# A change to a kernel

A Trainium2 kernel in raw Bass. Each change is traced through the code before it is run; then its result is given, and at the end why.

## The inputs

From the reference program:

~~~python
D_MODEL = 1024
BATCH = 1
SEQ = 256
DEPTH = 2
N_MIXERS = 4
GRID_W = 64
CONV_K = 5
NORM_EPS = 1e-6
GDN_HEADS = 8
GDN_DK = 128
GDN_DV = 128
GDN_CHUNK = 64
GDN_QK = GDN_HEADS * GDN_DK
GDN_V = GDN_HEADS * GDN_DV
GDN_CONV_CH = 2 * GDN_QK + GDN_V
GDN_IN = GDN_CONV_CH + GDN_V + 4 * GDN_HEADS
SSD_INNER = 2 * D_MODEL
SSD_HEADDIM = 64
SSD_HEADS = SSD_INNER // SSD_HEADDIM
SSD_GROUPS = 4
SSD_STATE = 128
SSD_CHUNK = 64
SSD_BC = SSD_GROUPS * SSD_STATE
SSD_CONV_CH = SSD_INNER + 2 * SSD_BC
SSD_IN = SSD_INNER + SSD_CONV_CH + 2 * SSD_HEADS
SWA_HEADS = 16
SWA_KV_HEADS = 4
SWA_HEADDIM = 64
SWA_WINDOW = 128
SWA_IN = (SWA_HEADS + 2 * SWA_KV_HEADS) * SWA_HEADDIM
SWA_OUT = SWA_HEADS * SWA_HEADDIM
ROPE_THETA = 10000.0
NA_HEADS = 16
NA_HEADDIM = 64
NA_ROWS = 8
NA_COLS = 16
NA_WIDTH = NA_HEADS * NA_HEADDIM
NA_IN = 3 * NA_WIDTH
PEER_HEADS = 8
PEER_NKEYS = 128
PEER_EXPERTS = PEER_NKEYS * PEER_NKEYS
PEER_QDIM = 256
PEER_HALF = PEER_QDIM // 2
PEER_TOPK = 16
~~~

The reference program's inputs, by name, type and shape:

~~~text
x: float32 [1, 256, 1024]
norm_mix: float32 [2, 1024]
norm_ffn: float32 [2, 1024]
norm_final: float32 [1024]
gdn_w_in: float32 [1, 1024, 4128]
gdn_conv: float32 [1, 5, 3072]
gdn_a_log: float32 [1, 2, 8]
gdn_dt_bias: float32 [1, 2, 8]
gdn_norm: float32 [1, 128]
gdn_w_out: float32 [1, 1024, 1024]
ssd_w_in: float32 [1, 1024, 5184]
ssd_conv: float32 [1, 5, 3072]
ssd_conv_b: float32 [1, 3072]
ssd_a_log: float32 [1, 2, 32]
ssd_dt_bias: float32 [1, 2, 32]
ssd_d: float32 [1, 32]
ssd_norm: float32 [1, 2048]
ssd_w_out: float32 [1, 2048, 1024]
swa_w_in: float32 [0, 1024, 1536]
swa_sink: float32 [0, 16]
swa_w_out: float32 [0, 1024, 1024]
na_w_in: float32 [0, 1024, 3072]
na_rpb: float32 [0, 16, 15, 31]
na_w_out: float32 [0, 1024, 1024]
peer_w_q: float32 [2, 1024, 2048]
peer_keys: float32 [2, 8, 2, 128, 128]
peer_u: float32 [2, 16384, 1024]
peer_v: float32 [2, 16384, 1024]
~~~

## The kernel

This version passes the check below. Parts that the changes do not touch are left out, as marked.

~~~python
from contextlib import ExitStack
import numpy as np
import concourse.bass as bass
from concourse import mybir
F32 = mybir.dt.float32
F32R = mybir.dt.float32r
F16 = mybir.dt.float16
U32 = mybir.dt.uint32
ALU = mybir.AluOpType
ACT = mybir.ActivationFunctionType
AX = mybir.AxisListType
P = 128
D = 1024
KD = D // P
T = 256
NT = T // P
# ... lines 17 to 27 left out
SR = SH // SG
# ... lines 29 to 33 left out
PH = 8
HP = 2 * PH
TOPK = 16
NEG = -3.0e38
RING = 4
SPLIT = 4
EARLY = 56
GATE_SCALE = 2.0 ** 15
# ... lines 42 to 47 stand in the diff
    levels = [(i // (1 << level)) ^ 1 == j // (1 << level) for level in range(LEVELS)]
    return [np.stack([np.asarray(r, np.float32) for r in m], axis=1) for m in (rows, levels)]
C_EYE, C_UPI, C_LOI, C_ONE, C_IOTA, C_ALL = range(6)
def weight_stream(a):
    order = []
    order += [(("gq", m), a["gdn_qkv"][m]) for m in range(GC)]
    for hf in range(2):
        order += [(("gz", hf, k), a["gdn_z"][hf, k]) for k in range(KD // 2)]
    order += [(("go", k), a["gdn_out"][k]) for k in range(GH)]
    tables = []
    def peer(lyr):
        run = [(("pq", lyr, m), a["peer_wq"][lyr, m]) for m in range(HP)]
# ... lines 60 to 62 left out
    order += [(("sx", m), a["ssd_xbc"][xbc_tile(m)]) for m in range(SC)]
    for nb in range(SG):
        order += [(("sz", nb, k), a["ssd_z"][nb, k]) for k in range(KD // 2)]
# ... lines 66 to 68 left out
def hybrid_encoder(nc, a, out):
    order, at, tables = weight_stream(a)
    ctx = ExitStack()
    with ctx:
        def sb(name, shape, dt=F32):
            return ctx.enter_context(nc.sbuf_tensor(name, shape, dt))
        def sem(name):
            return ctx.enter_context(nc.semaphore(name))
        PS = [ctx.enter_context(nc.psum_tensor(f"bank{i}", [P, 512], F32)) for i in range(8)]
        def cutter(tensor, size):
# ... lines 79 to 90 left out
            take.at = at_column
# ... lines 92 to 94 left out
        def flat(v, names):
            return v.rearrange(f"p {names} -> p ({names})")
        def turned(i):
            return 0 if i % 2 else 4
        x_sb = sb("x_sb", [P, NT, D])
        hT = [sb("hT_" + s, [P, KD, T], F32R) for s in ("hi", "lo")]
        ring = sb("ring", [P, RING, D])
        w_part = [sb("w_" + s, [P, SPLIT, D // 2], F32R) for s in ("hi", "lo")]
        p_ag = [sb("p_ag_" + s, [P, 2, T], F32R) for s in ("hi", "lo")]
        const = sb("const", [P, C_ALL, P])
        arena = sb("arena", [P, P * T])
# ... lines 106 to 108 left out
        h_tok = arena[:, 14336:14336 + NT * D].rearrange("p (t d) -> p t d", t=NT)
        h_junk = arena[:, 18432:18432 + D]
        last_gain = ring[:, 0, :]
        ident = const[:, C_EYE, :]
# ... lines 113 to 117 left out
        norm_w = tiny(4, KD)
        n_ss = tiny(2, NT)
        n_ms, n_root, n_inv, n_new, n_rstd, n_idle = (tiny(NT) for _ in range(6))
# ... lines 121 to 128 left out
        g_wg = take(KD, 4 * GH)
        g_gain = take(1, P)
        g_wgs = [p[:, 0, :].rearrange("p (k c) -> p k c", k=KD) for p in p_ag]
        g_lg = take(T)
        take = cutter(arena, P * T)
# ... lines 134 to 141 left out
        g_acc = flat(g_Y, "s d")[:, 0:4 * T].rearrange("p (s w) -> p s w", s=4)
        g_E = g_feat[:, 2 * GH:3 * GH, :]
        g_Er = flat(g_Y[:, 0:2 * GH, :], "s d").rearrange("p (h t) -> p h t", h=GH)
# ... lines 145 to 172 left out
        s_wg = take(KD, 2 * SH)
        s_wgs = [flat(p[:, :, :], "s t").rearrange("p (k c) -> p k c", k=KD) for p in p_ag]
# ... lines 175 to 180 left out
        take = cutter(arena, P * T)
# ... lines 182 to 192 left out
        take = cutter(arena, P * T)
        take(EARLY * T)
        p_qT = take(HP, T)
        p_s = take(NT, HP, P)
        p_cand = take(NT * PH, TOPK * TOPK)
        p_kT = flat(p_cand, "h k")[:, 0:HP * P].rearrange("p (h k) -> p h k", h=HP)
        p_hot = flat(p_qT, "h t").rearrange("p (h k) -> p h k", h=NT * PH)
        p_top = take(NT, HP, TOPK)
        p_idx = take(NT, HP, TOPK, dt=U32)
        p_idxf = take(NT, HP, TOPK)
# ... lines 203 to 208 left out
        p_gate = take(NT * PH, TOPK)
        p_live = 3 * NT * PH * TOPK
        p_live_end = take.at[0]
        p_map = arena[:, :].rearrange("p (i t) -> p i t", i=P)
# ... lines 213 to 218 stand in the diff
        s_row = flat(p_ag[0][:, :, :], "s t")
        mask = flat(p_ag[1][:, :, :], "s t")
        x_loaded, small_loaded, gain_loaded = [sem(f"x{t}_loaded") for t in range(NT)], sem("small_loaded"), sem("gain_loaded")
        root_primed = sem("root_primed")
        const_loaded = sem("const_loaded")
        last_gain_loaded = sem("last_gain_loaded")
        landed = [sem(f"unit_landed{i}") for i in range(RING)]
        hi_ready, lo_ready = sem("hi_ready"), sem("lo_ready")
        half_used = sem("half_used")
        dve_chain = sem("dve_chain")
        n_sq, n_mean, n_rooted, n_h, n_hTps, n_hT = (sem("n_" + s) for s in (
# ... lines 230 to 235 stand in the diff
            "g_tokps g_toksb g_sqsum g_mean g_root g_qk g_backps g_backsb g_bc g_minus g_E g_kq g_Ah g_A g_P g_mask g_Yps g_Y "
            "g_Zps g_TT g_eye g_XT g_Xps g_X g_kS g_U0 g_vn0 g_S1ps g_S1 g_RQ g_v1 g_int g_U1 g_vn1 g_Ops g_O g_osum g_omean g_oroot g_gz g_og "
            "s_gate_ps s_gateb s_gexp s_yg s_zs s_centred s_conved s_silued s_gact s_da s_cum s_cumsb s_nac s_tokps s_toksb s_skip "
            "s_cbps s_cb s_bc s_floor s_logdt masked s_zraw s_e s_sum s_m s_yps s_y s_ss s_mean s_root "
            "p_q p_sps p_s p_ex p_exd p_key p_Tps p_Tsb p_hot p_hotS p_hotB p_dist p_mapps p_mul p_gelu p_gated p_ag_hi p_ag "
            "finished stored").split()}
# ... lines 242 to 244 left out
        def _(sp):
            for t in range(NT):
                sp.dma_start(x_sb[:, t, :], a["x"][:, t, :]).then_inc(x_loaded[t], 16)
# ... lines 248 to 270 left out
            sp.wait_ge(half_used, 2 * len(order))
            sp.dma_start(last_gain, a["norm_final"].partition_broadcast(P)).then_inc(last_gain_loaded, 16)
            for t in range(NT):
                sp.wait_ge(SEM["finished"], t + 1)
                sp.dma_start(out[:, t, :], x_sb[:, t, :]).then_inc(SEM["stored"], 16)
            sp.wait_ge(SEM["stored"], 16 * NT)
        @block.tensor
        def _(pe):
            def mm(o, w, r, first=True, last=True):
                return pe.matmul(o, w, r, start=first, stop=last)
# ... lines 281 to 284 left out
            def half(n, hf, it=0, step=0):
                pe.wait_ge(lo_ready, it * step + (2 * n + hf + 1))
                return (2 * n + hf) % SPLIT
            def turn_h(i):
                for e in range(KEEP_WARM if i else 3):
                    if i:
                        mm(PS[3][:, :], hT[0][:, 0, 0:P], hT[0][:, 0:2, :])
# ... lines 292 to 307 stand in the diff
                        k = 2 * q + kk
                        s = half(at[(*name, q)], kk)
                        for t in range(NT):
                            last = part_mm(PS[bank + t][:, :], lambda p: hT[p][:, k, t * P:(t + 1) * P],
                                           lambda p: w_part[p][:, s, :], k == 0, k == KD - 1)
                        last.then_inc(half_used, 1)
            def columns(o, n, it=0, step=0, fresh=None):
                for hf in range(2):
                    s = half(n, hf, it, step)
                    for kk in range(KD // 2):
                        k = KD // 2 * hf + kk
                        await_h(fresh, k)
                        last = part_mm(o, lambda p: w_part[p][:, s, kk * P:(kk + 1) * P],
                                       lambda p: hT[p][:, k, :], k == 0, k == KD - 1)
                    last.then_inc(half_used, 1)
            def rows_of(n, src, first, last_one, it=0, step=0):
                for hf in range(2):
                    s = half(n, hf, it, step)
                    for t in range(NT):
                        last = part_mm(PS[4 + 2 * t + hf][:, :], lambda p: src(p, t),
                                       lambda p: w_part[p][:, s, :], first, last_one)
                    last.then_inc(half_used, 1)
            def by_channel(name, bank, fresh=None):
                columns(PS[bank][:, 0:T], at[name], fresh=fresh)
            def out_row(name, k, tiles):
                rows_of(at[(name, k)], lambda p, t: hT[p][:, k % KD, t * P:(t + 1) * P], k == 0, k == tiles - 1)
            def spread_row(bank, h):
                mm(bank[:, :], pick[:, h:h + 1].to_broadcast([P, P]), s_row[:, :], True, False)
                both = mask[:, 0:4 * P].rearrange("p (d o i) -> p d o i", d=2, o=2)[:, :, 0:1, :].to_broadcast([P, 2, NT, P])
                return mm(bank[:, :].rearrange("p (d c i) -> p d c i", d=2, c=NT), mask[:, 3 * P:4 * P], both, False, True)
            def gate_logits(wg, n):
                for k in range(KD):
                    last = part_mm(PS[3][0:n, 0:T], lambda p: wg[p][:, k, :], lambda p: hT[p][:, k, :], k == 0, k == KD - 1)
                return last
            def turn_logits(lg, n):
                for t in range(NT):
                    last = pe.transpose(PS[3][:, T + t * n:T + (t + 1) * n], lg[0:n, t * P:(t + 1) * P], ident[0:n, 0:n])
                return last
            def gdn():
                def turn_tok(gi):
# ... lines 348 to 350 left out
                    for t in range(NT):
                        for e in range(2):
                            last = pe.transpose(PS[4 + gi % 3][:, (2 * t + e) * P:(2 * t + e + 1) * P],
                                                g_feat[:, 2 * gi + e, t * P:(t + 1) * P], ident)
# ... lines 355 to 364 left out
                for m in range(GC):
                    if m >= CONV_BANKS:
                        pe.wait_ge(SEM["g_conved"], m - CONV_BANKS + 1)
                    by_channel(("gq", m), m % CONV_BANKS, None if m else 0)
# ... lines 369 to 385 left out
                for gi in range(GH):
# ... lines 387 to 389 left out
                    for e in range(2):
                        for t in range(NT):
                            last = pe.transpose(PS[2 + gi % 4][:, (2 * e + t) * P:(2 * e + t + 1) * P],
                                                g_tok[:, t, 2 * gi + e, :], ident)
# ... lines 394 to 417 left out
                def x_step(n):
# ... lines 419 to 422 left out
                    for e in range(4):
                        last = pe.transpose(PS[4 + n % 2][:, e * P:(e + 1) * P], g_XT[:, 4 * b + e, :], ident)
# ... lines 425 to 506 left out
            def ssd():
                def turn_tok(gi):
# ... lines 509 to 511 left out
                    for t in range(NT):
                        for e in range(2):
                            last = pe.transpose(PS[4 + gi % 2][:, (2 * t + e) * P:(2 * t + e + 1) * P],
                                                s_feat[:, 2 * gi + e, t * P:(t + 1) * P], ident)
# ... lines 516 to 541 left out
                for m in range(SC):
                    if m >= CONV_BANKS:
                        pe.wait_ge(SEM["s_conved"], m - CONV_BANKS + 1)
                    by_channel(("sx", m), m % CONV_BANKS, None if m else 2)
# ... lines 546 to 561 left out
                def spread(h):
# ... lines 563 to 566 left out
                    for st in range(NT):
                        o = PS[2 * (h % 2) + st][:, 0:3 * P]
                        mm(o, pick[:, h:h + 1].to_broadcast([P, P]), s_row[:, st * P:(st + 3) * P], True, False)
# ... lines 570 to 582 left out
                def gate_half(h):
                    nb, q, kk = h // SR, h // 2 % (KD // 2), h % 2
                    k = 2 * q + kk
                    if k == 0:
                        pe.wait_ge(SEM["s_zraw" if nb else "s_cb"], 2 * nb if nb else SG)
                    s = half(at[("sz", nb, q)], kk)
                    for t in range(NT):
                        last = part_mm(PS[6 + t][:, :], lambda p: hT[p][:, k, t * P:(t + 1) * P],
                                       lambda p: w_part[p][:, s, :], k == 0, k == KD - 1)
                    last.then_inc(half_used, 1)
# ... lines 593 to 609 left out
                def turn_y(gi):
# ... lines 611 to 613 left out
                    for kk in range(2):
                        for t in range(NT):
                            k = 2 * gi + kk
                            last = pe.transpose(PS[gi % 4][:, (2 * kk + t) * P:(2 * kk + t + 1) * P],
                                                s_y[:, t, k * P:(k + 1) * P], ident)
# ... lines 619 to 623 left out
                for k in range(SX):
                    if k % 2 == 0:
                        pe.wait_ge(oT_lo, 4 + k // 2 + 1)
                    out_row("so", k, SX)
                    if k == 1:
                        turn_y(2)
# ... lines 630 to 641 stand in the diff
                    if g >= 4:
# ... lines 643 to 649 stand in the diff
                    pe.wait_ge(SEM["p_gated"], it * tiles + ((P - EARLY) * lyr + i - EARLY - 1))
                elif tiles or i >= 2:
                    pe.wait_ge(SEM["p_gelu"], it * tiles + (P * lyr + i - 1))
                columns(PS[i % 2][:, 0:T], n, it, 8)
            def values(lyr, i, n, it=0, tiles=0, first=False, last_one=False):
                pe.wait_ge(SEM["p_ag"], it * tiles + (P * lyr + i + 1))
# ... lines 656 to 661 stand in the diff
                    for i in range(4, 8):
                        hidden(lyr, i, n0 + i, it, 4)
                pe.wait_ge(SEM["p_key"], lyr + 1)
                mm(PS[7][:, T:T + P], ident, iota)
                for e in range(2):
                    for t in range(NT):
                        v = flat(p_key[:, e, t * PH:(t + 1) * PH, :], "h k")
                        pe.transpose(PS[6][:, e * T + t * P:e * T + (t + 1) * P], v, ident)
                for t in range(NT):
                    last = pe.transpose(PS[7][:, t * P:(t + 1) * P], flat(p_gate[:, t * PH:(t + 1) * PH, :], "h k"), ident)
# ... lines 672 to 704 left out
                    for i in range(4, 8):
                        values(lyr, i, n1 + i, it, 4)
                for i in range(P - 4, P):
                    values(lyr, i, n1 + i, last_one=i == P - 1)
# ... lines 709 to 720 stand in the diff
        def _(dve):
            chain = [0]
            def link(ins):
                chain[0] += 1
                ins.then_inc(dve_chain, 1)
                dve.wait_ge(dve_chain, chain[0])
            def wide(v, n):
                return v.rearrange("p (a o) -> p a o", o=1).to_broadcast([v.shape[0], v.shape[1], n])
            def rows(v, n):
                return v.rearrange("p (o c) -> p o c", o=1).to_broadcast([v.shape[0], n, v.shape[1]])
# ... lines 731 to 736 left out
            def norm_stats(i):
                dve.wait_ge(n_sq, 2 * NT * (i + 1))
                dve.scalar_tensor_tensor(n_ms, n_ss[:, 0], EPS, n_ss[:, 1], ALU.add, ALU.add).then_inc(n_mean, 1)
                dve.wait_ge(n_mean, i + 1)
                link(dve.reciprocal(n_inv, n_ms))
                dve.wait_ge(n_rooted, i + 1)
                link(dve.tensor_tensor(n_inv, n_inv, n_root, ALU.mult))
                link(dve.tensor_tensor(n_new, n_inv, n_root, ALU.mult))
                link(dve.scalar_tensor_tensor(n_rstd, n_new, 3.0, n_inv, ALU.subtract, ALU.mult))
            def norm(i):
                norm_stats(i)
                for b in range(4):
                    for t in range(NT):
                        c = slice(2 * b * P, 2 * (b + 1) * P)
# ... lines 751 to 759 stand in the diff
            def rest_of_oT(base, gi):
                dve.wait_ge(oT_ready, base + gi + 1)
                b = gi % 4
                dve.tensor_tensor(hT[1][:, 2 * b:2 * b + 2, :], PS[b][:, :].rearrange("p (e t) -> p e t", e=2),
                                  hT[0][:, 2 * b:2 * b + 2, :].bitcast(F32), ALU.subtract).then_inc(oT_lo, 1)
            def rest_of_unit(n, it=0, step=0):
                for hf in range(2):
                    rest_of_half(n, hf, it, step)
            def rest_of_half(n, hf, it=0, step=0):
                dve.wait_ge(hi_ready, it * step + (2 * n + hf + 1))
                s = (2 * n + hf) % SPLIT
                dve.tensor_tensor(w_part[1][:, s, :], ring[:, n % RING, hf * 512:(hf + 1) * 512],
                                  w_part[0][:, s, :].bitcast(F32), ALU.subtract).then_inc(lo_ready, 1)
            def residual(last_unit):
                for hf in range(2):
                    dve.wait_ge(half_used, 2 * last_unit + hf + 1)
                    for t in range(NT):
                        v = x_sb[:, t, hf * 512:(hf + 1) * 512]
                        dve.tensor_tensor(v, PS[4 + 2 * t + hf][:, :], v, ALU.add).then_inc(x_added, 1)
            def make_mask():
                dve.tensor_scalar(mask[:, 0:P], upper, 1.0, 1.0e30, ALU.subtract, ALU.mult).then_inc(SEM["masked"], 1)
                dve.tensor_scalar(mask[:, P:2 * P], upper, 0.0, None, ALU.mult).then_inc(SEM["masked"], 1)
                dve.tensor_scalar(mask[:, 2 * P:3 * P], lower, 1.0, 1.0e30, ALU.subtract, ALU.mult).then_inc(SEM["masked"], 1)
                dve.tensor_copy(mask[:, 3 * P:4 * P], ident).then_inc(SEM["masked"], 1)
# ... lines 784 to 796 left out
            def gdn():
# ... lines 798 to 817 left out
                for m in range(GC):
# ... lines 819 to 828 left out
                    if m == 10:
                        dve.wait_ge(SEM["g_cum"], 1)
                        link(dve.tensor_copy(flat(g_gc, "t c"), PS[3][:, 0:32]))
                        dve.tensor_tensor(flat(g_gt, "t c"), PS[3][:, 32:64], flat(g_gc, "t c"), ALU.subtract).then_inc(SEM["g_cumsb"], 1)
                        dve.tensor_scalar(g_z, g_gc, -1.0, None, ALU.mult).then_inc(SEM["g_minus"], 1)
                    if m == 7:
                        dve.tensor_scalar(p_ag[0][:, 1, :], flat(const[:, 0:2, :], "m i"), 0.0, None, ALU.mult)
# ... lines 836 to 846 left out
                for j in range(4):
                    v = g_tok[:, :, 4 * j:4 * j + 4, :]
                    r = g_rstd[:, :, 4 * j:4 * j + 4].rearrange("p t (c o) -> p t c o", o=1).to_broadcast([P, NT, 4, P])
# ... lines 850 to 869 left out
                def extend(n):
# ... lines 871 to 879 left out
                    if level in (0, LEVELS - 1):
                        last = dve.tensor_tensor(v, v, change, ALU.subtract)
# ... lines 882 to 909 left out
                for i, q4 in enumerate(quads):
# ... lines 911 to 915 left out
                    dve.tensor_tensor(vp, g_tok[:, c, 2 * GH + h0:2 * GH + h0 + 4, :], vp, ALU.subtract).then_inc(SEM["g_v1"], 1)
# ... lines 917 to 950 left out
            def ssd():
# ... lines 952 to 971 left out
                for m in range(SC):
# ... lines 973 to 984 left out
                    if m == 10:
                        dve.wait_ge(SEM["s_cum"], 1)
                        dve.tensor_copy(flat(s_ac, "t c"), PS[3][:, 0:128]).then_inc(SEM["s_cumsb"], 1)
# ... lines 988 to 991 left out
                    if m == 18:
                        dve.wait_ge(SEM["s_logdt"], 1)
                        dve.wait_ge(SEM["s_cumsb"], 1)
                        dve.tensor_tensor(s_nac, s_nac, s_ac, ALU.subtract).then_inc(SEM["s_nac"], 1)
# ... lines 996 to 1009 left out
                def gate_out(g):
                    dve.wait_ge(half_used, 2 * (at[("sz", g, 3)] + 1))
# ... lines 1012 to 1015 left out
                dve.wait_ge(lo_ready, 2 * at[("sz", 0, 2)])
# ... lines 1017 to 1067 left out
            def route(lyr):
                lane_in_bank, second_in_bank = PS[6][:, 0:TOPK], PS[6][:, T:2 * T]
                for g in range(8):
                    t, first_head = g // 2 % 2, 8 * (g // 4) + 4 * (g % 2)
                    dve.wait_ge(SEM["p_s"], 8 * lyr + g + 1)
# ... lines 1073 to 1088 left out
                dve.tensor_tensor(p_gate, p_best, p_best[:, :, 0:1].to_broadcast([P, NT * PH, TOPK]),
                                  ALU.subtract).then_inc(SEM["p_ex"], 1)
                link(dve.tensor_scalar(p_ab[:, 0], p_pos, 4, None, ALU.logical_shift_right))
                link(dve.tensor_scalar(p_ab[:, 1], p_pos, 15, None, ALU.bitwise_and))
                link(dve.tensor_copy(flat(p_abf, "e h k"), flat(p_ab, "e h k")))
# ... lines 1094 to 1100 left out
                def in_pairs(first_head, op):
                    for h in range(first_head, first_head + NT * PH // 2, 2):
                        last = op(h, slice(h, h + 2))
                    link(last)
                for e in range(2):
                    place = p_abf[:, e].rearrange("p h (k o) -> p h k o", o=1)
                    names = idx[:, :, e, :].rearrange("p h (o k) -> p h o k", o=1)
                    for h0 in (0, NT * PH // 2):
                        in_pairs(h0, lambda h, hs: dve.tensor_tensor(pair_in_bank(h), place[:, hs].to_broadcast(full), lane.to_broadcast(full), ALU.is_equal))
                        in_pairs(h0, lambda h, hs: dve.tensor_tensor(hot[:, hs], pair_in_bank(h), names[:, hs].to_broadcast(full), ALU.mult))
# ... lines 1111 to 1116 left out
                dve.memset(arena[:, EARLY * T:p_live_end - p_live], 1.0)
                dve.memset(arena[:, p_live_end:], 1.0)
                dve.wait_ge(SEM["p_Tps"], lyr + 1)
                dve.memset(arena[:, p_live_end - p_live:p_live_end], 1.0)
                dve.tensor_copy(flat(p_T[:, 0:2], "e t"), PS[6][:, :])
# ... lines 1122 to 1124 left out
                rounded = flat(p_A[:, 0], "e i")
                link(dve.tensor_copy(rounded, p_T[:, 3]))
                link(dve.tensor_copy(p_T[:, 2], rounded))
                link(dve.tensor_tensor(p_T[:, 3], p_T[:, 3], p_T[:, 2], ALU.subtract))
# ... lines 1129 to 1133 left out
                def weighed_keys(it, q, first):
# ... lines 1135 to 1137 left out
                    for u in range(3):
                        tok = bass.ds(it * 16 + (4 * q + u), 1)
                        dve.scalar_tensor_tensor(p_A[:, 4 * (q % 2) + u], lane, p_T[:, 0, tok], p_T[:, 2:4, tok].to_broadcast([P, 2, P]),
                                                 ALU.is_equal, ALU.mult).then_inc(SEM["p_hot"], 1)
                def second_keys(it, q):
                    lane = PS[7][:, T:T + P]
                    keys = p_T[:, 1, bass.ds(it * 16 + 4 * q, 4)].rearrange("p (t o) -> p t o", o=1).to_broadcast([P, 4, P])
# ... lines 1145 to 1151 left out
                def weigh_hidden(i, it=0):
                    dve.wait_ge(SEM["p_gelu"], it * 4 + (P * lyr + i + 1))
                    row = p_map[:, i, :] if isinstance(it, int) else flat(p_map[:, bass.ds(it * 4 + i, 1), :], "i t")
# ... lines 1155 to 1177 left out
            def experts(lyr):
# ... lines 1179 to 1183 left out
                def parts(i, it=0, tiles=0):
                    if tiles or i >= 2:
                        dve.wait_ge(half_used, it * 8 + 2 * (n1 + i - 1))
                    v = flat(p_map[:, bass.ds(it * tiles + i, 1), :], "i t") if tiles else p_map[:, i, :]
                    link_in_loop(dve.tensor_copy(p_ag[0][:, i % 2, :], v), it, tiles, P * lyr + i)
                    dve.tensor_tensor(p_ag[1][:, i % 2, :], v, p_ag[0][:, i % 2, :].bitcast(F32),
                                      ALU.subtract).then_inc(SEM["p_ag"], 1)
# ... lines 1191 to 1204 left out
                    parts(i + 2)
                residual(n3 - 1)
            dve.memset(n_root, 1.0).then_inc(root_primed, 1)
            for t in range(NT):
# ... lines 1209 to 1220 stand in the diff
            link(dve.tensor_scalar(n_rstd, n_rstd, -0.5, None, ALU.mult))
            dve.wait_ge(last_gain_loaded, 16)
            for t in range(NT):
                dve.scalar_tensor_tensor(x_sb[:, t, :], x_sb[:, t, :], n_rstd[:, t:t + 1], last_gain, ALU.mult, ALU.mult
                                         ).then_inc(SEM["finished"], 1)
        @block.scalar
        def _(act):
            def copy(o, i, scale=1.0):
                return act.activation(o, i, ACT.Copy, scale=scale)
            def split_half(n, hf, it=0, step=0):
                if n >= len(order):
                    return
                if hf == 0:
                    act.wait_ge(landed[n % RING], it * (step * 16 // (2 * RING)) + 16 * (n // RING + 1))
                if 2 * n + hf >= SPLIT:
                    act.wait_ge(half_used, it * step + (2 * n + hf + 1 - SPLIT))
                copy(w_part[0][:, (2 * n + hf) % SPLIT, :], ring[:, n % RING, hf * 512:(hf + 1) * 512]).then_inc(hi_ready, 1)
            def split(n, it=0, step=0):
                for hf in range(2):
                    split_half(n, hf, it, step)
            def norm_squares(i):
                if not i:
                    act.wait_ge(root_primed, 1)
                act.activation(n_idle, n_root, ACT.Sqrt)
                for part in range(4):
                    hf, t = divmod(part, 2) if i else (part % 2, part // 2)
                    if i:
                        act.wait_ge(x_added, 4 * (i - 1) + part + 1)
                    else:
                        act.wait_ge(x_loaded[t], 16)
                    act.activation(h_junk[:, (part % 2) * 512:(part % 2 + 1) * 512], x_sb[:, t, hf * 512:(hf + 1) * 512], ACT.Square,
                                   scale=D ** -0.5, accum_out=n_ss[:, hf, t:t + 1]).then_inc(n_sq, 1)
                    if part >= 1:
                        act.wait_ge(n_sq, 4 * i + part)
                act.wait_ge(n_mean, i + 1)
                act.activation(n_root, n_ms, ACT.Sqrt).then_inc(n_rooted, 1)
# ... lines 1257 to 1270 stand in the diff
                copy(pick[SH:2 * SH, :], const[SH:2 * SH, C_EYE, SH:2 * SH]).then_inc(picks, 1)
                copy(pick[2 * SH:P, :], const[2 * SH:P, C_EYE, 0:SH]).then_inc(picks, 1)
            def softplus_tail(ab, exps, n):
                act.wait_ge(exps, n)
                return act.activation(ab, ab, ACT.Ln, bias=1.0)
            def gdn():
# ... lines 1277 to 1282 left out
                def z_out(hf, bank):
                    act.wait_ge(half_used, 2 * (at[("gz", hf, 3)] + 1))
                    for t in range(NT):
                        copy(g_siluz[:, t, hf * 512:(hf + 1) * 512], PS[bank + t][:, :]).then_inc(SEM["g_zraw"], 1)
# ... lines 1287 to 1290 left out
                for m in range(GC):
                    split_half(at[("gq", m)] + 2, 0)
                    act.wait_ge(half_used, 2 * (at[("gq", m)] + 1))
                    copy(g_acc[:, m % 4, :], PS[m % CONV_BANKS][:, 0:T], g_conv[:, m, 2:3]).then_inc(SEM["g_centred"], 1)
                    split_half(at[("gq", m)] + 2, 1)
                    if m:
                        silu(m - 1)
                    if m in (1, 2, 4, 6):
                        s = slice((m - 1 if m < 3 else m // 2) * 8, (m if m < 3 else m // 2 + 1) * 8)
                        copy(g_TT[:, s, :], const[:, C_EYE:C_EYE + 1, :].to_broadcast([P, 8, P])).then_inc(SEM["g_eye"], 1)
# ... lines 1301 to 1317 left out
                z = at[("gz", 0, 0)]
                split(z + 2)
                act.wait_ge(SEM["g_mean"], 1)
                act.activation(g_root, g_ms, ACT.Sqrt).then_inc(SEM["g_root"], 1)
                split(z + 3)
                split(z + 4)
                split(z + 5)
# ... lines 1325 to 1328 left out
                for gi in range(GH):
                    act.wait_ge(SEM["g_backps"], gi + 1)
                    copy(g_feat[:, 2 * gi:2 * gi + 2, :], PS[2 + gi % 4][:, :].rearrange("p (e t) -> p e t", e=2)).then_inc(SEM["g_backsb"], 1)
                    if gi in (3, 6):
                        split(z + 6 + gi // 6)
# ... lines 1334 to 1340 left out
                def pick_xt(n):
# ... lines 1342 to 1346 left out
                    for e in range(2):
                        last = copy(dst[:, :, :, e, :], src[:, :, 1 - e, :, e, :])
                    last.then_inc(SEM["g_XT"], 1)
                def x_out(n):
                    b = n % GB
                    act.wait_ge(SEM["g_Xps"], n - GB + 1)
                    copy(g_X[:, 4 * b:4 * b + 4, :], PS[4 + n % 2][:, :].rearrange("p (s d) -> p s d", s=4)).then_inc(SEM["g_X"], 1)
                pick_xt(GB)
                for n in range(GB, LEVELS * GB):
# ... lines 1356 to 1360 left out
                    if n in (2 * GB, 2 * GB + 1):
                        split(z + n)
# ... lines 1363 to 1365 left out
                for i, q4 in enumerate(quads):
                    act.wait_ge(SEM["g_S1ps"], i + 1)
                    copy(g_S[:, 4 * q4:4 * q4 + 4, :], PS[4 + q4][:, :].rearrange("p (s d) -> p s d", s=4)).then_inc(SEM["g_S1"], 1)
                for i, q4 in enumerate(quads):
                    d, h0 = q4 // 2, 4 * (q4 % 2)
                    act.wait_ge(SEM["g_RQ"], i + 1)
                    for e in range(4):
                        s = d * GH + h0 + e
                        last = copy(g_inter[:, 4 * q4 + e, :], PS[4 + q4][:, e * P:(e + 1) * P], g_egq[:, 1 - d, s:s + 1])
# ... lines 1375 to 1383 left out
                for b in range(4):
                    act.wait_ge(oT_psum, b + 1)
                    copy(hT[0][:, 2 * b:2 * b + 2, :], PS[b][:, :].rearrange("p (e t) -> p e t", e=2)).then_inc(oT_ready, 1)
                for k in range(GH - 1):
                    split(at[("go", k)] + 2)
            def ssd():
# ... lines 1390 to 1393 left out
                for m in range(SC):
                    split_half(at[("sx", m)] + 2, 0)
                    act.wait_ge(half_used, 2 * (at[("sx", m)] + 1))
                    c = xbc_tile(m)
                    copy(s_acc[:, m % 4, :], PS[m % CONV_BANKS][:, 0:T], s_conv[:, c, 2:3]).then_inc(SEM["s_centred"], 1)
                    split_half(at[("sx", m)] + 2, 1)
# ... lines 1400 to 1416 left out
                def group_gate(g):
                    for t in range(NT):
# ... lines 1419 to 1422 left out
                        else:
                            act.wait_ge(half_used, 2 * (at[("sz", g, 3)] + 1))
# ... lines 1425 to 1431 left out
                for h in range(SH):
# ... lines 1433 to 1436 left out
                    act.activation(flat(e[:, 0, 0:2, :], "s i"), b0[:, 0:2 * P], ACT.Exp, bias=s_nac[:, 0, h:h + 1])
                    act.activation(e[:, 0, 2, :], b0[:, 2 * P:3 * P], ACT.Exp, bias=s_nac[:, 0, SH + h:SH + h + 1])
                    act.activation(e[:, 1, 0, :], b1[:, 0:P], ACT.Exp, bias=s_nac[:, 1, h:h + 1])
                    act.activation(flat(e[:, 1, 1:3, :], "s i"), b1[:, P:3 * P], ACT.Exp, bias=s_nac[:, 1, SH + h:SH + h + 1]
# ... lines 1441 to 1443 left out
                    split_half(at[("sz", 0, 0)] + h // 2 + 2, h % 2)
# ... lines 1445 to 1453 left out
                def y_out(gi):
                    act.wait_ge(oT_psum, 4 + gi + 1)
                    b = gi % 4
                    copy(hT[0][:, 2 * b:2 * b + 2, :], PS[b][:, :].rearrange("p (e t) -> p e t", e=2)).then_inc(oT_ready, 1)
# ... lines 1458 to 1462 left out
                for k in range(SX):
                    if k < SX - 1:
                        split(at[("so", k)] + 2)
# ... lines 1466 to 1469 left out
                        y_out(k // 2 + 3)
            def route(lyr):
                for m in range(HP):
                    split_half(at[("pq", lyr, m)] + 2, 0)
# ... lines 1474 to 1483 stand in the diff
                def early(i, it=0, tiles=0):
                    split_half(n0 + i + 2, 0, it, 8)
                    act.wait_ge(half_used, it * 8 + 2 * (n0 + i + 1))
                    o = flat(p_map[:, bass.ds(it * tiles + i, 1), :], "i t") if tiles else p_map[:, i, :]
                    act.activation(o, PS[i % 2][:, 0:T], ACT.Gelu).then_inc(SEM["p_gelu"], 1)
                    split_half(n0 + i + 2, 1, it, 8)
                def late(i, it=0):
                    split_half(n0 + i + 2, 0, it, 8)
                    act.wait_ge(half_used, it * 8 + 2 * (n0 + i + 1))
# ... lines 1493 to 1504 left out
                def weighed_row(it, q, first=False):
# ... lines 1506 to 1514 left out
                    copy(low, high, p_ratio[:, nth]).then_inc(SEM["p_hotS"], 1)
# ... lines 1516 to 1535 left out
                with act.Fori(0, P // 4 - 1) as it:
                    for i in range(4):
                        split(n1 + i + 2, it, 8)
                for i in range(P - 4, P - 1):
                    split(n1 + i + 2)
            act.dma_start(const[:, :, :], a["const"]).then_inc(const_loaded, 16)
# ... lines 1542 to 1553 stand in the diff
        @block.gpsimd
        def _(pool):
            def rows(v, n):
                return v.rearrange("p (o c) -> p o c", o=1).to_broadcast([v.shape[0], n, v.shape[1]])
            def wide(v, n):
                return v.rearrange("p (a o) -> p a o", o=1).to_broadcast([v.shape[0], v.shape[1], n])
# ... lines 1560 to 1568 left out
            def rest_of_unit(n, it=0, step=0):
                for hf in range(2):
                    pool.wait_ge(hi_ready, it * step + (2 * n + hf + 1))
                    s = (2 * n + hf) % SPLIT
                    pool.tensor_tensor(w_part[1][:, s, :], ring[:, n % RING, hf * 512:(hf + 1) * 512],
                                       w_part[0][:, s, :].bitcast(F32), ALU.subtract).then_inc(lo_ready, 1)
            def rest_of_units(first, end):
# ... lines 1576 to 1582 stand in the diff
                        rest_of_unit(tables[lyr] + 2 + q, it, 8)
            def load_keys(lyr):
                pool.wait_ge(x_added, 8 * lyr + 4)
                pool.dma_start(p_kT, a["peer_kT"][lyr]).then_inc(keys_loaded, 16)
            def split_gates(wg, parts, hi, lo):
                pool.tensor_copy(parts[0], wg).then_inc(hi, 1)
                pool.wait_ge(hi, 1)
                pool.tensor_tensor(parts[1], wg, parts[0].bitcast(F32), ALU.subtract).then_inc(lo, 1)
            pool.wait_ge(small_loaded, 16 * N_SMALL)
            split_gates(g_wg, g_wgs, SEM["g_wg_hi"], SEM["g_wg_lo"])
            rest_of_units(0, at[("go", 0)])
# ... lines 1594 to 1599 left out
            rest_of_units(at[("go", 0)], at[("go", 2)])
# ... lines 1601 to 1611 left out
            for b in range(4):
                pool.wait_ge(SEM["g_O"], b + 1)
                pool.tensor_tensor(flat(g_og[:, 4 * b:4 * b + 4, :], "s d"), flat(g_o[:, 4 * b:4 * b + 4, :], "s d"),
                                   g_siluz[:, b // 2, (b % 2) * 512:(b % 2 + 1) * 512], ALU.mult).then_inc(SEM["g_og"], 1)
            rest_of_units(at[("go", 2)], at[("pq", 0, 0)] + 1)
            load_keys(0)
            early_experts(0, at[("pq", 0, 0)])
            pool.wait_ge(SEM["p_mul"], 64)
# ... lines 1620 to 1626 stand in the diff
            split_gates(s_wg, s_wgs, SEM["s_wg_hi"], SEM["s_wg_lo"])
            rest_of_units(at[("sx", 2)], at[("sz", 0, 2)])
            pool.wait_ge(SEM["s_silued"], SC)
            pool.dma_start(s_gain, a["ssd_norm"].partition_broadcast(P)).then_inc(gain_loaded, 16)
# ... lines 1631 to 1650 left out
            pool.wait_ge(lo_ready, 2 * at[("so", 2)])
            rest_of_units(at[("so", 2)], at[("pq", 1, 0)] + 1)
            load_keys(1)
            early_experts(1, at[("pq", 1, 0)])
def layout(i):
    c = np.ascontiguousarray
    def by_token(w):
        n = w.shape[1] // 512
        return c(w.reshape(KD // 2, 2, P, n, 512).transpose(3, 0, 2, 1, 4).reshape(n, KD // 2, P, D))
    def by_channel(w):
        n = w.shape[1] // P
        return c(w.reshape(KD, P, n, P).transpose(2, 1, 0, 3).reshape(n, P, D))
    def gates(w):
        return c(w.reshape(KD, P, -1).transpose(1, 0, 2))
# ... lines 1665 to 1669 left out
    return {
        "x": c(i["x"][0].reshape(NT, P, D).transpose(1, 0, 2)),
        "const": masks, "levels": levels.astype(np.float16),
        "norms": c(np.stack([i["norm_mix"][0], i["norm_ffn"][0], i["norm_mix"][1], i["norm_ffn"][1]])
                   .reshape(4, KD, P).transpose(2, 0, 1)),
        "norm_final": i["norm_final"],
        "gdn_qkv": by_channel(g[:, :qkv]), "gdn_z": by_token(g[:, qkv:qkv + D]), "gdn_gates": gates(g[:, qkv + D:]),
# ... lines 1677 to 1679 left out
        "ssd_z": by_token(s[:, :SI]), "ssd_xbc": by_channel(s[:, SI:SI + ch]), "ssd_gates": gates(s[:, SI + ch:]),
# ... lines 1681 to 1683 left out
        "peer_wq": np.stack([by_channel(i["peer_w_q"][n]) for n in range(2)]),
        "peer_kT": c(i["peer_keys"].reshape(2, HP, P, P).transpose(0, 3, 1, 2)),
        "peer_u": c(i["peer_u"].reshape(2, P, P, KD, P).transpose(0, 1, 4, 3, 2).reshape(2, P, P, D)),
# ... lines 1687 to 1700 left out
~~~

## The check

Each version is built for the chip and then run in the instruction-level simulator with its race detector on. The run must end, and the outputs must be finite and agree with the reference within bounds. A version can fail by a data race, a semaphore race, a deadlock, NaN or inf, wrong values, a read of memory that it has not written, or a refusal by the build. The simulator fills memory that was never written with NaN and refuses most reads of bytes that still belong to an earlier tile. The race detector takes semaphore waits and drains, with what follows from them, as order. Queue order serves between TensorE's matmuls and transposes, except in the row-tile case below; on another engine it does not order a compute instruction's write after an earlier compute instruction's read, whatever the distance. It also counts as data races, when nothing orders them, two engines on one PSUM bank and 32-partition quadrant, reads included; two matmuls from different row tiles of one tiling mode into one bank and quadrant; and two Pool instructions in which different Q7 cores both read or both write the same 16 partitions, the cores being counted from each operand's start partition. A wait on an engine's compute instruction covers its earlier compute instructions. Most reads of SBUF or PSUM bytes last written under another tensor's name are refused, padding included.

## Change 1, to the kernel above

~~~diff
--- before.py
+++ after.py
@@ -42,6 +42,7 @@
 KEEP_WARM = 18
 EXP_AT, TURN_AT = 36, 48
 CONV_BANKS = 3
+RSTD_AT = 4
 def host_constants():
     j, i = np.arange(P)[:, None], np.arange(P)[None, :]
     rows = [j == i, j <= i, j >= i, np.ones((P, P)), np.broadcast_to(i, (P, P))]
@@ -213,6 +214,7 @@
         take = cutter(work, 6 * T)
         p_T = take(4, T)
         p_B = take(4 * P).bitcast(F16).rearrange("p (b s d) -> p b s d", b=2, s=4)
+        rstd_row = arena[:, 0:T]
         p_minus, p_minus_key, p_ratio = (g_scratch[:, i * (T // 4):(i + 1) * (T // 4)] for i in range(3))
         row = [flat(p_ag[0][i * SH:(i + 1) * SH, :, :], "s t") for i in range(2)]
         pick = sb("pick", [P, SH], F32R)[:, :]
@@ -230,6 +232,9 @@
             "squares", "mean", "root", "h", "hT_psum", "hT"))
         row_hi, row_lo, picks, n_hTlo, oT_lo, keys_loaded, s_wg_loaded = sem("row_hi"), sem("row_lo"), sem("picks"), sem("n_hT_lo"), sem("oT_lo"), sem("keys_loaded"), sem("s_wg_loaded")
         x_added = sem("x_added")
+        raw_turned, raw_hi, raw_lo = sem("raw_turned"), sem("raw_hi"), sem("raw_lo")
+        rstd_ready, rstd_spread, n_scaled = sem("rstd_ready"), sem("rstd_spread"), sem("n_scaled")
+        scaled_hi, scaled_lo = sem("scaled_hi"), sem("scaled_lo")
         oT_psum, oT_ready, o_ready = sem("oT_psum"), sem("oT_ready"), sem("o_ready")
         SEM = {s: sem(s) for s in (
             "g_wg_hi g_wg_lo g_lg_ps g_lg_sb s_wg_hi s_wg_lo s_lg_ps s_lg_sb g_zraw g_beta_sum g_gate_ps g_zs g_centred g_conved g_silued g_gateb g_gact g_gexp g_gg g_betas g_cum g_cumsb g_exps "
@@ -292,16 +297,22 @@
                     else:
                         mm(PS[3][:, :], ident, const[:, 0:4, :])
                 for b in range(4):
-                    pe.wait_ge(n_h, 8 * i + 2 * (b + 1))
+                    pe.wait_ge(n_h, 8 * (i // 2) + 2 * (b + 1))
                     for kk in range(2):
                         for t in range(NT):
                             k = 2 * b + kk
                             last = pe.transpose(PS[turned(i) + b][:, (2 * kk + t) * P:(2 * kk + t + 1) * P],
                                                 h_tok[:, t, k * P:(k + 1) * P], ident)
                     last.then_inc(n_hTps, 1)
+            def turn_raw(b):
+                for kk in range(2):
+                    for t in range(NT):
+                        k = 2 * b + kk
+                        last = pe.transpose(PS[b][:, (2 * kk + t) * P:(2 * kk + t + 1) * P], x_sb[:, t, k * P:(k + 1) * P], ident)
+                last.then_inc(raw_turned, 1)
             def await_h(fresh, k):
                 if fresh is not None:
-                    pe.wait_ge(n_hTlo, KD * fresh + k + 1)
+                    pe.wait_ge(n_hTlo, KD * (fresh // 2) + k + 1)
             def by_token(name, bank, first, end):
                 for q in range(first, end):
                     for kk in range(2):
@@ -630,12 +641,51 @@
                         turn_y(3)
                     elif k % 2 and k // 2 + 3 < SX // 2:
                         turn_y(k // 2 + 3)
+            def first_queries(lyr):
+                def query(m):
+                    return PS[4 + m][:, 0:T]
+                def by_high_raw(m, hf, kks):
+                    s = half(at[("pq", lyr, m)], hf)
+                    for kk in kks:
+                        k = KD // 2 * hf + kk
+                        if m == 0:
+                            pe.wait_ge(raw_hi, KD * lyr + k + 1)
+                        for p in range(2):
+                            mm(query(m), w_part[p][:, s, kk * P:(kk + 1) * P], hT[0][:, k, :], k == 0 and p == 0, False)
+                def by_low_raw(m, hf):
+                    s = half(at[("pq", lyr, m)], hf)
+                    for kk in range(KD // 2):
+                        k = KD // 2 * hf + kk
+                        pe.wait_ge(raw_lo, KD * lyr + k + 1)
+                        last = mm(query(m), w_part[0][:, s, kk * P:(kk + 1) * P], hT[1][:, k, :], False, k == KD - 1)
+                    last.then_inc(half_used, 1)
+                pe.wait_ge(x_added, 8 * lyr + 2)
+                turn_raw(0)
+                turn_raw(1)
+                by_high_raw(0, 0, (0, 1))
+                pe.wait_ge(x_added, 8 * lyr + 4)
+                turn_raw(2)
+                by_high_raw(0, 0, (2, 3))
+                turn_raw(3)
+                by_high_raw(0, 1, range(KD // 2))
+                by_high_raw(1, 0, range(KD // 2))
+                by_low_raw(0, 0)
+                by_low_raw(0, 1)
+                by_high_raw(1, 1, range(KD // 2))
+                by_low_raw(1, 0)
+                by_low_raw(1, 1)
             def route(lyr):
-                for m in range(HP):
-                    if m >= 2:
-                        pe.wait_ge(SEM["p_q"], HP * lyr + m - 1)
-                    by_channel(("pq", lyr, m), 4 + m % 2, None if m else 2 * lyr + 1)
+                first_queries(lyr)
+                for m in range(2, HP):
+                    pe.wait_ge(SEM["p_q"], HP * lyr + m - 1)
+                    if m == RSTD_AT:
+                        pe.wait_ge(rstd_ready, lyr + 1)
+                        for t in range(NT):
+                            last = mm(PS[6][:, t * P:(t + 1) * P], n_rstd[:, t:t + 1].to_broadcast([P, P]), ident)
+                        last.then_inc(rstd_spread, 1)
+                    by_channel(("pq", lyr, m), 4 + m % 2)
                 pe.wait_ge(SEM["p_q"], HP * (lyr + 1))
+                pe.wait_ge(n_scaled, 1 + KD * lyr)
                 pe.wait_ge(keys_loaded, 16 * (lyr + 1))
                 for g in range(8):
                     t, first_head = g // 2 % 2, 8 * (g // 4) + 4 * (g % 2)
@@ -643,7 +693,7 @@
                         pe.wait_ge(SEM["p_s"], 8 * lyr + g - 3)
                     for e in range(4):
                         hp = first_head + e
-                        last = mm(PS[2 + g % 4][:, e * P:(e + 1) * P], p_qT[:, hp, t * P:(t + 1) * P], p_kT[:, hp, :])
+                        last = mm(PS[4 + g % 4][:, e * P:(e + 1) * P], p_qT[:, hp, t * P:(t + 1) * P], p_kT[:, hp, :])
                     last.then_inc(SEM["p_sps"], 1)
             def hidden(lyr, i, n, it=0, tiles=0):
                 if i >= EARLY + 2 or i == EARLY + 1 and tiles and not isinstance(it, int):
@@ -656,6 +706,7 @@
                 rows_of(n, lambda p, t: p_ag[p][:, i % 2, t * P:(t + 1) * P], first, last_one, it, 8)
             def experts(lyr):
                 n0 = tables[lyr]
+                pe.wait_ge(scaled_lo, KD // 2 * (lyr + 1))
                 for i in range(4):
                     hidden(lyr, i, n0 + i)
                 with pe.Fori(0, TURN_AT // 4 - 1) as it:
@@ -709,12 +760,10 @@
             pe.wait_ge(const_loaded, 32)
             turn_h(0)
             gdn()
-            turn_h(1)
             route(0)
             experts(0)
             turn_h(2)
             ssd()
-            turn_h(3)
             route(1)
             experts(1)
         @block.vector
@@ -751,9 +800,29 @@
                         dve.tensor_scalar(h_tok[:, t, c], x_sb[:, t, c], n_rstd[:, t:t + 1], -0.5, ALU.mult, ALU.mult).then_inc(n_h, 1)
                 for k in range(KD):
                     if k % 2 == 0:
-                        dve.wait_ge(n_hT, KD * i + k + 2)
+                        dve.wait_ge(n_hT, KD * (i // 2) + k + 2)
                     dve.scalar_tensor_tensor(hT[1][:, k, :], PS[turned(i) + k // 2][:, (k % 2) * T:(k % 2 + 1) * T], norm_w[:, i, k:k + 1],
                                              hT[0][:, k, :].bitcast(F32), ALU.mult, ALU.subtract).then_inc(n_hTlo, 1)
+            def raw_norm(i):
+                lyr = i // 2
+                def turned_part(k):
+                    return PS[k // 2][:, (k % 2) * T:(k % 2 + 1) * T]
+                for k in range(KD):
+                    dve.wait_ge(raw_hi, KD * lyr + k + 1)
+                    dve.scalar_tensor_tensor(hT[1][:, k, :], turned_part(k), norm_w[:, i, k:k + 1],
+                                             hT[0][:, k, :].bitcast(F32), ALU.mult, ALU.subtract).then_inc(raw_lo, 1)
+                norm_stats(i)
+                dve.tensor_scalar(n_rstd, n_rstd, -0.5, None, ALU.mult).then_inc(rstd_ready, 1)
+                dve.wait_ge(raw_lo, KD * (lyr + 1))
+                dve.wait_ge(rstd_spread, lyr + 1)
+                link(dve.tensor_copy(rstd_row, PS[6][:, 0:T]))
+                for k in range(KD):
+                    dve.scalar_tensor_tensor(turned_part(k), turned_part(k), norm_w[:, i, k:k + 1], rstd_row,
+                                             ALU.mult, ALU.mult).then_inc(n_scaled, 1)
+                for b in range(KD // 2):
+                    dve.wait_ge(scaled_hi, KD // 2 * lyr + b + 1)
+                    dve.tensor_tensor(flat(hT[1][:, 2 * b:2 * b + 2, :], "k t"), PS[b][:, :],
+                                      flat(hT[0][:, 2 * b:2 * b + 2, :], "k t").bitcast(F32), ALU.subtract).then_inc(scaled_lo, 1)
             def rest_of_rows(i, heads, o):
                 dve.wait_ge(row_hi, i + 1)
                 dve.tensor_tensor(o, PS[7][0:heads, :], row[0][0:heads, :].bitcast(F32), ALU.subtract).then_inc(row_lo, 1)
@@ -1209,12 +1278,12 @@
                 dve.wait_ge(x_loaded[t], 16)
             norm(0)
             gdn()
-            norm(1)
+            raw_norm(1)
             route(0)
             experts(0)
             norm(2)
             ssd()
-            norm(3)
+            raw_norm(3)
             route(1)
             experts(1)
             norm_stats(4)
@@ -1257,14 +1326,21 @@
             def norm(i):
                 norm_squares(i)
                 if i:
-                    split(at[(None, ("pq", 0, 0), ("sx", 0), ("pq", 1, 0))[i]] + 1)
+                    split(at[("sx", 0)] + 1)
                 if i == 0:
                     split(0)
                     split(1)
                     act.wait_ge(const_loaded, 32)
                 for k in range(KD):
-                    act.wait_ge(n_hTps, 4 * i + k // 2 + 1)
+                    act.wait_ge(n_hTps, 4 * (i // 2) + k // 2 + 1)
                     copy(hT[0][:, k, :], PS[turned(i) + k // 2][:, (k % 2) * T:(k % 2 + 1) * T], norm_w[:, i, k:k + 1]).then_inc(n_hT, 1)
+            def raw_norm(i):
+                lyr = i // 2
+                split(at[("pq", lyr, 1)])
+                for k in range(KD):
+                    act.wait_ge(raw_turned, 4 * lyr + k // 2 + 1)
+                    copy(hT[0][:, k, :], PS[k // 2][:, (k % 2) * T:(k % 2 + 1) * T], norm_w[:, i, k:k + 1]).then_inc(raw_hi, 1)
+                norm_squares(i)
             def rows_out(heads):
                 copy(row[0][0:heads, :], PS[7][0:heads, :]).then_inc(row_hi, 1)
                 copy(pick[0:SH, :], const[0:SH, C_EYE, 0:SH]).then_inc(picks, 1)
@@ -1474,10 +1550,15 @@
                     act.wait_ge(half_used, 2 * (at[("pq", lyr, m)] + 1))
                     copy(p_qT[:, m, :], PS[4 + m % 2][:, 0:T]).then_inc(SEM["p_q"], 1)
                     split_half(at[("pq", lyr, m)] + 2, 1)
+                act.wait_ge(n_scaled, KD * (lyr + 1))
+                for b in range(KD // 2):
+                    copy(flat(hT[0][:, 2 * b:2 * b + 2, :], "k t"), PS[b][:, :]).then_inc(scaled_hi, 1)
+                act.wait_ge(rstd_ready, lyr + 1)
                 for g in range(8):
                     t, first_head = g // 2 % 2, 8 * (g // 4) + 4 * (g % 2)
                     act.wait_ge(SEM["p_sps"], 8 * lyr + g + 1)
-                    copy(p_s[:, t, first_head:first_head + 4, :], PS[2 + g % 4][:, :].rearrange("p (e k) -> p e k", e=4)).then_inc(SEM["p_s"], 1)
+                    copy(p_s[:, t, first_head:first_head + 4, :], PS[4 + g % 4][:, :].rearrange("p (e k) -> p e k", e=4),
+                         n_rstd[:, t:t + 1]).then_inc(SEM["p_s"], 1)
             def experts(lyr):
                 n0 = tables[lyr]
                 n1 = n0 + P
@@ -1542,12 +1623,12 @@
             act.dma_start(norm_w, a["norms"]).then_inc(const_loaded, 16)
             norm(0)
             gdn()
-            norm(1)
+            raw_norm(1)
             route(0)
             experts(0)
             norm(2)
             ssd()
-            norm(3)
+            raw_norm(3)
             route(1)
             experts(1)
             norm_squares(4)
@@ -1576,7 +1657,6 @@
                 for n in range(first, end):
                     rest_of_unit(n)
             def early_experts(lyr, start):
-                pool.wait_ge(n_h, 16 * (lyr + 1))
                 rest_of_units(start + 1, tables[lyr] + 2)
                 with pool.Fori(0, P // 4) as it:
                     for q in range(4):
@@ -1620,7 +1700,7 @@
             pool.dma_start(s_wg, a["ssd_gates"]).then_inc(s_wg_loaded, 16)
             pool.wait_ge(lo_ready, 2 * at[("sx", 0)])
             rest_of_units(at[("sx", 0)], at[("sx", 1)])
-            pool.wait_ge(n_h, 24)
+            pool.wait_ge(n_h, 16)
             rest_of_units(at[("sx", 1)], at[("sx", 2)])
             pool.wait_ge(s_wg_loaded, 16)
             pool.wait_ge(half_used, 2 * at[("sx", 0)])
~~~

### Trace

1. The diff, in order.
- `RSTD_AT = 4` is a new constant.
- `rstd_row = arena[:, 0:T]` is a new view of row 0 of `p_map`.
- Nine new semaphores: `raw_turned`, `raw_hi`, `raw_lo`, `rstd_ready`, `rstd_spread`, `n_scaled`, `scaled_hi`, `scaled_lo`, each with a per-layer count (eight of these), with `x_added` unchanged beside them.
- PE: `turn_h` and `await_h` count by `i // 2`. `turn_raw(b)` transposes `x_sb` into bank b.
- PE: `first_queries` accumulates in banks 4 and 5. `route` spreads rstd in bank 6 at m = 4. Scores move to banks 4 to 7. `experts` waits on `scaled_lo`.
- DVE: `norm` counts by `i // 2`. `raw_norm` reads banks 0 to 3 into `hT[1]`, scales those banks in place, then rewrites `hT[1]`.
- ACT: `raw_norm` copies banks 0 to 3 into `hT[0]`. `route` recopies them and scales `p_s` by `n_rstd`.
- Pool: the `n_h` wait in `early_experts` goes, and 24 becomes 16.

2. Count of semaphores. The list holds `raw_turned, raw_hi, raw_lo`, then `rstd_ready, rstd_spread, n_scaled`, then `scaled_hi, scaled_lo`. That is eight, so the "nine" of step 1 is corrected. The growth in space is nil, because `rstd_row` is a view.

3. Counts of the kept norms. `norm(0)` and `norm(2)` each give `n_h` 4 × 2 = 8. PE waits 8·(i//2) + 2(b+1): 2 to 8 for i = 0, and 10 to 16 for i = 2. Pool's `wait_ge(n_h, 16)` is met at the end of `norm(2)`. `n_hTps` goes 1 to 4, then 5 to 8. `n_hT` and `n_hTlo` go to 8, then 16. The fresh value 2 for `("sx", 0)` gives 8·1 + k + 1. These agree.

4. Do the transposes of `x_sb` read finished sums? `residual` increments `x_added` for hf = 0, t = 0 and 1, then for hf = 1. PE waits `8 * lyr + 2` before `turn_raw(0)` and `turn_raw(1)`, which read k = 0 to 3, columns 0 to 511. It waits `+ 4` before `turn_raw(2)` and `turn_raw(3)`, columns 512 to 1023. For lyr = 1 the base is 8, after the gdn and expert residuals. This closes on the two waits.

5. Are banks 4 and 5 free? The residual reads `PS[4 + 2 * t + hf]`: banks 4 and 6 for hf = 0, and 5 and 7 for hf = 1. Bank 4 is written after `x_added` 2, and bank 5 after 4. Both are free. Banks 0 to 3 were last read by ACT's oT copies and by `rest_of_oT`. Those DVE reads precede the residual on DVE and follow `oT_ready`, so the `x_added` wait covers both.

6. Weight slots. With n = at[pq,0], the four halves 2n to 2n+3 fill the four slots. ACT's `split(at[("pq", lyr, 1)])` needs `half_used` 2n − 1 and 2n, which the previous out rows give. gdn's loop ends with `split(at[("go", 6)] + 2)`, which is pq 0. PE increments `half_used` in the order (0,0), (0,1), (1,0), (1,1), each after the last read of its slot. There is no cycle. Bank 4 gets start only at k = 0, p = 0 and stop at k = 7 in the low part. The transposes between them land in banks 2 and 3, so they clear no bits of bank 4.

7. The first pass over banks 0 to 3 by two engines. ACT runs
`act.wait_ge(raw_turned, 4 * lyr + k // 2 + 1)` and
`copy(hT[0][:, k, :], PS[k // 2][:, (k % 2) * T:(k % 2 + 1) * T], ...).then_inc(raw_hi, 1)`.
DVE runs
`dve.wait_ge(raw_hi, KD * lyr + k + 1)` and then a `scalar_tensor_tensor` that reads `turned_part(k)`, which is `PS[k // 2]`.
Does DVE enter a bank while ACT may still be in it?
 - k = 0: DVE waits for `raw_hi` 1. ACT's copy for k = 1 reads bank 0, columns 256 to 511. It needs only `raw_turned` 1, already met, and increments `raw_hi` to 2. DVE's read of bank 0, columns 0 to 255, needs only 1. ACT waits for nothing from DVE here. The two reads of bank 0, on all quadrants, have no order.
 - k = 4, lyr 0: DVE waits for 5, while ACT's k = 5 copy starts on the same bank 2 straight after k = 4.
 - k = 6: DVE waits for 7, and ACT's k = 7 copy reads bank 3.
 - Odd k: DVE k = 1 waits for 2, and ACT has moved to bank 1. Those are clean.
The kept `norm` has `if k % 2 == 0: dve.wait_ge(n_hT, KD * (i // 2) + k + 2)`, which holds DVE until both halves of the bank are copied. The new loop has no such margin. The Trainium skill, in PSUM — Partial Sum Buffer, states that ScalarE and VectorE reading one bank and quadrant at once collide, even at disjoint columns. The check counts this as a data race, reads included.

8. Could another wait supply the order? Before this loop DVE waits in the residual on `half_used` from PE's out rows, which precede `turn_raw`. These come before ACT's copies and do not cover k = 1. ACT's next dependence on DVE is `n_mean` inside `norm_squares`, after its whole loop; it gives no edge from DVE k = 0 to ACT k = 1. For banks 2 and 3 the transposes come after `x_added` 4, so DVE is already done with its residual and free to meet ACT. The suspicion stands.

9. The remaining places. At m = 4, PE waits on `rstd_ready`, which needs ACT's `norm_squares`. That precedes ACT's `route`, and DVE's loop needs only `raw_hi`, so there is no cycle. The fp32 matmul gives rstd[j] in column j on every partition. DVE's copy to `rstd_row` waits on `rstd_spread`.

10. Scaling in place runs on DVE after ACT's raw reads, since DVE waited for all eight `raw_hi`. It waits on `raw_lo` for its own reads. ACT's `wait_ge(n_scaled, KD * (lyr + 1))` and its earlier `half_used` wait for the last query protect bank and `hT[0]`. `scaled_hi` b + 1 lets DVE into bank b only after ACT's single copy of the whole bank, so this second pass is clean.

11. PE writes scores in bank 6 after `n_scaled` 1 + 8·lyr, which follows DVE's read of bank 6. `hidden` writes banks 0 and 1 after `scaled_lo` 4(lyr + 1). `rstd_row` is overwritten by GELU row 0 only after PE has passed that wait. Queries stay unscaled and the scores take `n_rstd[:, t:t + 1]`, so the arithmetic holds. Parts of DVE's `route` are left out, so its use of bank 6 is not fully checked.

12. Weighing. Values, counts and slots hold as far as printed. The one fault is at DVE k = 0 against ACT k = 1 on bank 0, repeated for each even k. It is missing from the order on every schedule, and it is met in the first `raw_norm`. The forecast is a data race by a PSUM bank conflict between ScalarE and VectorE.

Verdict before the run: it fails with a data race (chance of passing: 4 in 100).

### Result

The version failed with a data race.

~~~text
PsumBankConflict: PSUM bank conflict (core 0): DVE READ(bank0) and the earlier Activation READ(bank0) both use PSUM bank 0, partitions 0-31, and nothing orders them: the earlier instruction is Activation instruction #349 and engine DVE is only synchronized with Activation instructions through #348.
Prior Instruction I-11057 : ACT Activation wait:S[raw_turned]>=1 out=[dt.float32r@hT_hi_set+256:[[2048, 128], [1, 256]]] in=[dt.float32@bank0_set+256:[[512, 128], [1, 256]], 0, dt.float32@small_set+9:[[1660, 128], [1, 1]], 0] func=ActivationFunctionType.Copy  update:S[raw_hi]++1
Current Instruction I-7943 : DVE TensorScalarPtr wait:S[raw_hi]>=1 out=[dt.float32r@hT_lo_set:[[2048, 128], [1, 256]]] in=[dt.float32@bank0_set:[[512, 128], [1, 256]], dt.float32@small_set+8:[[1660, 128], [1, 1]], dt.float32@hT_hi_set:[[2048, 128], [1, 256]]] op0=AluOpType.mult reverse0=False op1=AluOpType.subtract reverse1=False apply_transpose=False is_tensor_scalar_addr=False is_scalar_tensor_tensor=True is_tensor_tensor_scan=False negate_second_output=False  update:S[raw_lo]++1
~~~

## Trying a fix

Step 7 found this fault. Instruction #349 is ACT's k = 1 copy from `bank0_set+256`; DVE's k = 0 read waits for `raw_hi` 1 and is synchronized only through #348. The repair makes each even k wait for both copies of its bank, on all four banks.

~~~diff
--- before.py
+++ after.py
@@ -809,5 +809,6 @@
                     return PS[k // 2][:, (k % 2) * T:(k % 2 + 1) * T]
                 for k in range(KD):
-                    dve.wait_ge(raw_hi, KD * lyr + k + 1)
+                    if k % 2 == 0:
+                        dve.wait_ge(raw_hi, KD * lyr + k + 2)
                     dve.scalar_tensor_tensor(hT[1][:, k, :], turned_part(k), norm_w[:, i, k:k + 1],
                                              hT[0][:, k, :].bitcast(F32), ALU.mult, ALU.subtract).then_inc(raw_lo, 1)
~~~

DVE now enters bank k // 2 only after ACT's second copy from it; the odd k follows under the same wait. The last count is KD * lyr + 8, which ACT reaches without needing DVE, so no cycle arises, and the later in-place scaling still follows all eight copies. No space is added. The remaining risk is a second fault hidden until now, likely in the left-out part of `route` around bank 6 or the reused arena. Chance of passing: 77 in 100.

The patched version passed the check.

The run confirms that waiting for both ACT copies orders the paired reads; the patched version was not run on a chip. It cures the fault and gives up only the overlap inside a bank. The forecast's "ACT reaches without needing DVE" is false: `raw_turned` follows PE's `x_added` waits, which DVE's `residual` serves. That comes before this loop, so no cycle arises. The suspected second fault did not appear.

## Why change 1 failed

The deciding rule is that ScalarE and VectorE may not be in one PSUM bank and quadrant without an order between them, reads and disjoint columns included. The check states it, and so does the Trainium skill's page PSUM — Partial Sum Buffer. Before the change, `norm` kept it with a `n_hT` wait at each even k for both copies of the bank.

On a chip. Reads that overlap would raise `PSUM_COLLISION` and mostly return wrong data, by the same page. Whether these two meet in time there was not run.

The trace in hindsight. Step 7 decided it, with the exact pair.

Step 1 is false where it says "Nine new semaphores"; the count is eight, as step 2 corrects. Step 3 is inexact where it puts `n_h` 16 at the end of `norm(2)`: the last `h_tok` write brings it, before that norm's `hT[1]` writes. The wait is still met. Step 8 is false where it calls `n_mean` ACT's next dependence on DVE: `norm_squares` first waits on `x_added`, which DVE increments in `residual`. Those waits too come after ACT's copy loop and count only the residual before DVE's k = 0, so step 8's conclusion stands.

The patched version's pass supports, in the simulator, the closures of steps 3 to 6 and 9 to 11. Step 11 left DVE's `route` partly unchecked because its lines are left out; the pass settles that for the check only. Step 6 takes the order of the weight halves partly from lines not printed in full.

To carry over. When a change adds or rewrites a wait between two engines that share a PSUM bank, check that each access by one engine is ordered, before or after, against every access by the other to the same bank and 32-partition quadrant, not just to the columns needed.
